# A change to a kernel

A Trainium2 kernel in Tile. Each change is traced through the code before it is run; then its result is given, and at the end why.

## The inputs

From the reference program:

~~~python
D_MODEL = 1024
BATCH = 1
SEQ = 2048
DEPTH = 1
GRID_W = 64
CTX_LEN = 256
N_MIXERS = 2
N_A_LAYERS = (DEPTH + N_MIXERS - 1) // N_MIXERS
N_B_LAYERS = DEPTH // N_MIXERS
EPS = 1e-6
HG_EXPAND = 128
HG_HEADS = D_MODEL // HG_EXPAND
HG_DK = HG_EXPAND
HG_DV = D_MODEL // HG_HEADS
HG_F = HG_HEADS * HG_DK
CHUNK = 64
D_RNN = D_MODEL
LRU_BLOCKS = 4
LRU_BW = D_RNN // LRU_BLOCKS
LRU_CONV_W = 4
LRU_C = 8.0
D_FF = 2816
FFN_CONV_W = 3
kernel_name = "hybrid_hgrn2_rglru_convffn_prefix_dit"
_drawn_inputs = setup_inputs
def setup_inputs(seed: int = 0) -> dict:
    key = jax.random.key(seed)
    ks = iter(jax.random.split(key, 32))
    nrm = lambda shape, s: jax.random.normal(next(ks), shape, jnp.float32) * s
    D = D_MODEL
    a0 = jax.random.uniform(next(ks), (N_B_LAYERS, 2, D_RNN), jnp.float32, 0.9, 0.999)
    sig = a0 ** (1.0 / LRU_C)
    lam = jnp.log(sig) - jnp.log1p(-sig)
    return {
        "x": nrm((BATCH, SEQ, D), 1.0),
        "c": nrm((BATCH, D), 1.0),
        "ctx": nrm((BATCH, CTX_LEN, D), 1.0),
        "c_ctx": nrm((D,), 1.0),
        "w_ada": nrm((DEPTH, D, 6 * D), D ** -0.5),
        "b_ada": nrm((DEPTH, 6 * D), 0.02),
        "norm_g": 1.0 + nrm((DEPTH, 2, D), 0.02),
        "hg_w_in": nrm((N_A_LAYERS, D, 5 * D), D ** -0.5),
        "hg_lb_logits": nrm((N_A_LAYERS + 1, 2, HG_F), 0.1),
        "hg_gnorm": 1.0 + nrm((N_A_LAYERS, HG_DV), 0.02),
        "hg_w_out": nrm((N_A_LAYERS, D, D), D ** -0.5),
        "lru_w_in": nrm((N_B_LAYERS, D, 2 * D_RNN), D ** -0.5),
        "lru_conv_w": nrm((N_B_LAYERS, LRU_CONV_W, D_RNN), LRU_CONV_W ** -0.5),
        "lru_conv_b": nrm((N_B_LAYERS, D_RNN), 0.02),
        "lru_wa": nrm((N_B_LAYERS, 2, LRU_BLOCKS, LRU_BW, LRU_BW), LRU_BW ** -0.5),
        "lru_ba": nrm((N_B_LAYERS, 2, D_RNN), 0.02),
        "lru_wx": nrm((N_B_LAYERS, 2, LRU_BLOCKS, LRU_BW, LRU_BW), LRU_BW ** -0.5),
        "lru_bx": nrm((N_B_LAYERS, 2, D_RNN), 0.02),
        "lru_lambda": lam,
        "lru_w_out": nrm((N_B_LAYERS, D_RNN, D), D_RNN ** -0.5),
        "ffn_w_up": nrm((DEPTH, D, 2 * D_FF), D ** -0.5),
        "ffn_conv_w": nrm((DEPTH, FFN_CONV_W, 2 * D_FF), FFN_CONV_W ** -0.5),
        "ffn_conv_b": nrm((DEPTH, 2 * D_FF), 0.02),
        "ffn_w_down": nrm((DEPTH, D_FF, D), D_FF ** -0.5),
        "final_g": 1.0 + nrm((D,), 0.02),
    }
def setup_inputs(seed=0):
    import zlib
    import numpy as np
    out = dict(_drawn_inputs(seed))
    spreads = {}
    factors = {'ctx': 8.0,
     'c_ctx': 6.804,
     'norm_g': 3.368,
     'hg_lb_logits': 8.0,
     'hg_gnorm': 4.748,
     'ffn_conv_b': 5.261,
     'final_g': 2.82}
    for name, (base, spread) in spreads.items():
        noise = np.random.default_rng([zlib.crc32(name.encode()), seed]).standard_normal(out[name].shape)
        drawn = base * np.exp(spread * noise) if base else spread * noise
        out[name] = __import__('jax').numpy.asarray(drawn.astype(out[name].dtype))
    for name, factor in factors.items():
        out[name] = (out[name] * factor).astype(out[name].dtype)
    return out
~~~

## The kernel

This version passes the check below. Parts that the changes do not touch are left out, as marked.

~~~python
import heapq
import numpy as np
from contextlib import ExitStack
import concourse.bass as bass
import concourse.tile as tile
import concourse.bacc as bacc
from concourse import mybir
from concourse.bass_utils import run_bass_kernel_spmd
F32 = mybir.dt.float32
F32R = mybir.dt.float32r
BF16 = mybir.dt.bfloat16
U32 = mybir.dt.uint32
AF = mybir.ActivationFunctionType
OP = mybir.AluOpType
AX = mybir.AxisListType
PSUM = bass.MemoryType.PSUM
DRAM = bass.MemoryType.DRAM
D = 1024
T = 2048
TC = 256
NH = 8
KT = 8
NT = T // 128
# ... lines 24 to 26 left out
HALF = T // 2
HT = NT // 2
# ... lines 29 to 32 left out
UT = 4
NS = 4 * UT
SEG = 33
def body(ctx, tc, a, out):
    nc = tc.nc
    pe, act, dve, pool, sp = nc.tensor, nc.scalar, nc.vector, nc.gpsimd, nc.sync
    cst = ctx.enter_context(tc.tile_pool(name="cst", bufs=1))
    dr = ctx.enter_context(tc.tile_pool(name="dr", bufs=1, space=DRAM))
    m_rows = [dr.tile([1, D], F32, name=f"m_row{i}") for i in range(4)]
    stash = [dr.tile([128, 4, NH, 128], F32, name=f"stash{i}") for i in range(NT)]
    lat_d = [dr.tile([128, D], F32, name=f"lat{i}") for i in range(NT)]
    vec = cst.tile([128, V_N], F32, name="vec")
    sp.dma_start(vec, a["vecs"])
    ident = cst.tile([128, 128], F32, name="ident")
    pool.memset(ident, 1.0)
    pool.affine_select(out=ident, in_=ident, pattern=[[-1, 128]], compare_op=OP.is_equal,
                       fill=0.0, base=0, channel_multiplier=1)
    def small(name, shape=(128, 8), dt=F32):
        return cst.tile(list(shape), dt, name=name)
    mhalf = small("mhalf")
    pool.memset(mhalf, -0.5)
    def rms_scale(dst, ss, n, width):
        dve.tensor_scalar(dst, ss, 1.0 / width, EPS, OP.mult, OP.add)
        pool.tensor_tensor(dst, dst, mhalf[:, 0:n], OP.pow)
    def split(h, l, src):
        act.activation(h, src, AF.Copy)
        dve.tensor_tensor(l, src, h.bitcast(F32), OP.subtract)
# ... lines 60 to 64 left out
    decb = small("decb", (128, NH, NT))
    def pool_(stack, name, bufs=1, **kw):
        return stack.enter_context(tc.tile_pool(name=name, bufs=bufs, reuse_waits="tile", **kw))
    def is_late(h, t):
        return h == NH - 1 and t == NT - 1
    def normalize(xt, junk, stp, on_act=False):
        ss = stp.tile([128, 1], F32, name="ss", tag="ss", bufs=2)
        rs = stp.tile([128, 1], F32, name="rs", tag="rs", bufs=2)
        act.activation(junk, xt, AF.Square, accum_out=ss)
        rms_scale(rs, ss, 1, D)
        if on_act:
            act.activation(xt, xt, AF.Copy, scale=rs)
        else:
            dve.tensor_scalar(xt, xt, rs, None, OP.mult)
    def transpose_mod(xt, hm, g, psp, A, B, tag, bufs, on_act):
        tp = psp.tile([128, 4, 128], F32, name="tp", tag=tag, bufs=bufs)
        for j in range(4):
            k = g * 4 + j
            pe.transpose(tp[:, j, :], xt[:, k * 128:(k + 1) * 128], ident)
        for j in range(4):
            k = g * 4 + j
            if on_act:
                act.activation(hm[:, k, :], tp[:, j, :], AF.Identity, bias=B[:, k:k + 1],
                               scale=A[:, k:k + 1])
            else:
                dve.tensor_scalar(hm[:, k, :], tp[:, j, :], A[:, k:k + 1], B[:, k:k + 1],
                                  OP.mult, OP.add)
    ch = ctx.enter_context(ExitStack())
    rawp = pool_(ch, "rawp", 2)
# ... lines 94 to 100 stand in the diff
    fix = pool_(c1, "fix")
    gp = pool_(c1, "gp", 2)
    xp = pool_(c1, "xp")
    def place(i, shape, dt, name):
        return hp.tile(shape, dt, name=name, tag=f"place{i}", bufs=1)
    TOK = [128, UT, 2, 4, 128]
    tok = {}
    tok_d = [[dr.tile(TOK, F32, name=f"tok{u}{kh}") for kh in range(2)] for u in range(2)]
    cxt = hq.tile([128, 2, 2, 2, 4, 128], F32R, name="cxt", tag="cxt", bufs=1)
# ... lines 110 to 113 left out
    def put_tok(hm, t, kh):
        src = hm[:, 4 * kh:4 * kh + 4]
        j = t % UT
        if t < 0:
            b = cxt[:, kh, t + 2]
            split(b[:, 0], b[:, 1], src)
        elif t < HT:
            b = block(t // UT, kh)[:, j]
            split(b[:, 0], b[:, 1], src)
        else:
            b = xp.tile([128, 2, 4, 128], F32R, name="stg", tag="stg", bufs=1)
            split(b[:, 0], b[:, 1], src)
            sp.dma_start(tok_d[t // UT - 2][kh][:, j], b.bitcast(F32))
    def x_tile(xt, t):
        src, r = (a["x"], t) if t >= 0 else (a["ctx"], t + 2)
        sp.dma_start(xt, src[r * 128:(r + 1) * 128])
    def load_w(h, ty):
        raw = rawp.tile([128, D], F32, name="raw", tag="raw")
        sp.dma_start(raw, a["w_in"][h, ty])
        w = wp.tile([128, 2, KT, 128], F32R, name="w", tag="w")
        split(w[:, 0], w[:, 1], raw.rearrange("p (k n) -> p k n", k=KT))
        return w
    def new_hm():
        return xp.tile([128, KT, 128], F32, name="hm", tag="hm", bufs=1)
    def load_x(xt, t, hm=None):
        x_tile(xt, t)
        junk = hm.rearrange("p k n -> p (k n)") if hm is not None else \
            xp.tile([128, D], F32, name="junk", tag="stg", bufs=1)
        normalize(xt, junk, gp, on_act=True)
    HEAD0 = (2, 1, 3, 0)
    staged = {}
    with ExitStack() as c0:
# ... lines 146 to 148 left out
        ada = [place(i, [128, 4, D], F32, "wada") for i in range(4)]
        def early_x(t):
            tag = ("ke", "ke", "kd", "qp", "qp", "qi", "qi")[t + 2]
            staged[t] = gp.tile([128, D], F32, name="x0", tag=tag, bufs=1 if tag == "kd" else 2)
            load_x(staged[t], t)
        act.activation(sil, vec[:, V_C:V_C + 16], AF.Sigmoid)
        dve.tensor_tensor(sil, sil, vec[:, V_C:V_C + 16], OP.mult)
        for k in range(KT):
            for i in range(2):
                n = 2 * k + i
                wt = ada[n // 4][:, n % 4]
                (sp if i else act).dma_start(
                    wt, a["w_ada"][k * 128:(k + 1) * 128, i * D:(i + 1) * D])
                for n in range(2):
                    pe.matmul(mps[2 * i + n], silv[:, k, :], wt[:, n * 512:(n + 1) * 512],
                              start=k == 0, stop=k == KT - 1)
# ... lines 165 to 167 left out
        m2 = [gp.tile([2, 512], F32, name="m2", tag="qg"[n // 2], bufs=2) for n in range(4)]
        for n in range(4):
            ada_done = act.activation(m2[n], mps[n], AF.Copy)
        mt = p0s.tile([128, 16, 2], F32, name="mt")
        for j in range(16):
            pe.transpose(mt[:, j, :], m2[j // 4][:, j % 4 * 128:(j % 4 + 1) * 128],
                         ident[0:2, 0:2])
        for i in (1, 0):
            dve.tensor_tensor(B1[i], mt[:, 0:8, i], vec[:, V_BA:V_BA + 8], OP.add)
            dve.tensor_tensor(A1[i], mt[:, 8:16, i], vec[:, V_BA + 8:V_BA + 16], OP.add)
            dve.scalar_tensor_tensor(A1[i], A1[i], 1.0, vec[:, V_NG:V_NG + 8], OP.add, OP.mult)
        hms = [new_hm(),
               xp.tile([128, KT, 128], F32, name="hm", tag="xt", bufs=1),
               gp.tile([128, KT, 128], F32, name="hm", tag="S", bufs=1)]
        for g in range(2):
            for j, hm in enumerate(hms):
                t = j - 2
                m = 0 if t >= 0 else 1
                transpose_mod(staged[t], hm, g, p0s, A1[m], B1[m], "tr", 3, (g + j) % 2)
# ... lines 187 to 192 left out
        lbw = gp.tile([128, 2, 128], F32, name="lbw", tag="so", bufs=2)
# ... lines 194 to 200 left out
        pool.tensor_tensor(e2f, eb, e2f, OP.pow)
        dve.tensor_tensor(mx, e2[:, 0], e2[:, 1], OP.add)
        dve.reciprocal(mx, mx)
        dve.tensor_tensor(lb, e2[:, 0], mx, OP.mult)
        dve.tensor_tensor(oml, e2[:, 1], mx, OP.mult)
    def gate_row(g, i, bias_col, p=rawp):
        sp.dma_start(g, m_rows[i].to_broadcast([128, D]))
        b = p.tile([128, D], F32, name="raw", tag="raw")
# ... lines 209 to 220 stand in the diff
            n = 128 // blk
            pool.affine_select(out=m, in_=m, pattern=[[-blk, n], [0, blk]],
                               compare_op=OP.is_ge, fill=0.0, base=0, channel_multiplier=1)
            pool.affine_select(out=m, in_=m, pattern=[[blk, n], [0, blk]],
                               compare_op=OP.is_ge, fill=0.0, base=blk - 1, channel_multiplier=-1)
        mf, mb = [fix.tile([128, 1, 128], F32, name=n) for n in ("mf", "mb")]
        for m, s in ((mf, 1), (mb, -1)):
            pool.memset(m, 1.0)
# ... lines 229 to 234 left out
        masks = [m.bitcast(U32).to_broadcast([128, UT, 128]) for m in (mb, mf)]
        scs = [ps.tile([128, UT, 128], F32, name=f"sc{d}", tag=f"sc{d}", bufs=1)
# ... lines 237 to 251 left out
        clock = [0]
        agenda = []
        def at(when, f):
            heapq.heappush(agenda, (when, len(asked), f))
            asked.append(when)
# ... lines 257 to 260 left out
        def tick():
            clock[0] += 1
            run(clock[0])
        def acc(z, w, rs):
            for k in range(KT):
                r = rs[k // 4]
# ... lines 267 to 269 left out
                pe.matmul(z, w[:, 1, k], h, start=False, stop=k == KT - 1, skip_group_check=True)
                tick()
        def project(w, u):
            n = 2 if u is None else UT
            z = ps.tile([128, n, 128], F32, name="z", tag="pj", bufs=3)
            acc(z, w, [cxt[:, kh] if u is None else tok[u, kh] for kh in range(2)])
            return z
        def make_tok(t, xt=None):
            got = [xt]
            hms = []
            def load():
                got[0] = xp.tile([128, D], F32, name="xt", tag="xt", bufs=1)
                hms.append(new_hm())
                load_x(got[0], t, hms[0])
            def put(g):
                if not hms:
                    hms.append(new_hm())
                transpose_mod(got[0], hms[0], g, ps, A1[0], B1[0], "tr", 1, g)
# ... lines 288 to 290 left out
        def gates(d, h, u, z):
            ns = 8 if u is None else NS
            F = Fs[1 if u is None else u][:, d, 0:ns, 1:SEG]
            zv = z.rearrange("p j (c t) -> p (j c) t", t=32)
            act.activation(F, zv[:, :, 31::-1] if d else zv, AF.Sigmoid)
            j = (1 - d) * NH + h
            act.activation(F, F, AF.Identity, bias=lb[:, j:j + 1], scale=oml[:, j:j + 1])
        def swish(z, tag):
            x = gp.tile([128, UT, 128], F32, name=tag, tag=tag, bufs=2)
            act.activation(x, z, AF.Sigmoid)
            dve.tensor_tensor(x, z, x, OP.mult)
            return x
        def factors(h, u, t0, q):
# ... lines 304 to 306 left out
            S = gp.tile([128, 2, NS, SEG], F32, name="S", tag="S", bufs=1)[:, :, 0:ns]
            flat = lambda x: x.rearrange("p c t -> p (c t)")
            for d in range(2):
                dve.tensor_tensor_scan(flat(S[:, d]), flat(F[:, d]), flat(d1[:, 0:ns]), 0.0,
                                       OP.mult, OP.max)
            def mid(name, shape=(2, NS, 32), bufs=2):
                return gp.tile([128, *shape], F32, name=name, tag=name, bufs=bufs)
# ... lines 314 to 322 left out
            pool.tensor_tensor(pre[:, :, :, 2], pre[:, :, :, 1], tot[:, :, :, 1], OP.mult)
            pool.tensor_tensor(pre[:, :, :, 3], pre[:, :, :, 2], tot[:, :, :, 2], OP.mult)
            pool.tensor_tensor(sd, pre[:, :, :, 3], tot[:, :, :, 3], OP.mult)
            pool.tensor_copy(suf[:, :, :, 2], tot[:, :, :, 3])
            pool.tensor_tensor(suf[:, :, :, 1], suf[:, :, :, 2], tot[:, :, :, 2], OP.mult)
            pool.tensor_tensor(suf[:, :, :, 0], suf[:, :, :, 1], tot[:, :, :, 1], OP.mult)
            TBf = TB.rearrange("p r s g -> p r (s g)")
            def scaled(dst, src, w):
                w = w[..., None].to_broadcast(list(w.shape) + [32])
                dve.tensor_tensor(dst, src, w, OP.mult)
# ... lines 333 to 336 left out
            pool.tensor_copy(decb[:, h, t0:t0 + nt], sd[:, 0])
# ... lines 338 to 341 left out
            for d in range(2):
                Fr = flat(F[:, d])[:, ::-1]
                dve.tensor_tensor_scan(Fr, Fr, flat(d1)[:, ::-1], 1.0, OP.mult, OP.max)
# ... lines 345 to 348 left out
            dve.tensor_tensor(qp[:, 0], qv, F[:, 0, :, 1:SEG], OP.mult)
            dve.tensor_tensor(qp[:, 1], qv, F[:, 1, :, 32:0:-1], OP.mult)
# ... lines 351 to 359 left out
            def halves(x, first):
                c = x[:, 0, first]
                step, inner = (32, [1, 32]) if len(x.shape) > 3 else (1, [0, 32])
                return bass.AP(tensor=c.tensor, offset=c.offset,
                               ap=[list(c.ap[0]), [(NS + 1 - 2 * first) * step, 2],
                                   [2 * step, NS // 2], inner])
            dve.tensor_tensor(halves(qp, 1), halves(qp, 1), halves(rt, 1), OP.mult)
            kd = mid("kd", bufs=1)
            scaled(kd, ke, TBf[:, 0:4:3])
            dve.tensor_tensor(halves(ke, 0), halves(ke, 0), halves(rt, 0), OP.mult)
            return kd, sd, ke, qp, qi, qm, km
        def turned(kd, s0, n):
            tr = ps.tile([128, n, 2, 128], F32, name="tr", tag="tr")
            for i in range(n):
                for d in range(2):
                    pe.transpose(tr[:, i, d], kd[:, d, 4 * (s0 + i):4 * (s0 + i) + 4], ident)
            kt = gp.tile([128, 2, 2, 128], F32, name="kt", tag="kt", bufs=2)
            act.activation(kt[:, 0:n], tr, AF.Copy)
            return kt
        def values(z, n):
            vt = gp.tile([128, UT, 128], F32, name="vt", tag="vt", bufs=1)
            act.activation(vt[:, 0:n], z, AF.Copy)
            v = gp.tile([128, UT, 128], F32, name="v", tag="v", bufs=2)
            def turn():
                tr = ps.tile([128, n, 128], F32, name="tr", tag="tr")
                for i in range(n):
                    pe.transpose(tr[:, i], vt[:, i], ident)
                act.activation(v[:, 0:n], tr, AF.Copy)
            return v, turn
        def context_state(h, kd, sd, v):
            kt = turned(kd, 0, 2)
            kv = ps.tile([128, 2, 2, 128], F32, name="kv", tag="kv")
            for s in range(2):
                for d in range(2):
                    pe.matmul(kv[:, d, s], kt[:, s, d], v[:, s], start=True, stop=True)
            kb = gp.tile([128, 2, 128], F32, name="kb", tag="sk", bufs=2)
            act.activation(kb, kv[:, 0], AF.Copy)
            dve.tensor_copy(Sf[:, h], kv[:, 1, 0])
            dve.scalar_tensor_tensor(Sf[:, h], Sf[:, h], sd[:, 1, 1:2], kv[:, 1, 1],
                                     OP.mult, OP.add)
            dve.scalar_tensor_tensor(Sb[:, h], kb[:, 1], sd[:, 0, 0:1], kb[:, 0],
                                     OP.mult, OP.add)
        def unit_steps(h, t0, made):
            kd, sd, ke, qp, qi, qm, km = made
            kts, states, vs = [], [], []
            at_ = gp.tile([128, UT, 128], F32, name="at", tag="at", bufs=2)
            q_ = act if h == NH - 1 and t0 == NT - UT else sp
            def scores():
# ... lines 408 to 410 left out
                kts.append(turned(kd, 0, 2))
                for s in range(UT):
                    for j in range(4):
                        qc = slice(2 - j // 2 * 2, 4 - j // 2 * 2)
                        score(0, s, km[:, s, j], j, qm[:, s, qc], qc)
                    for d in range(2):
                        for j in range(4):
                            qc = slice(j // 2 * 2, j // 2 * 2 + 2) if j % 2 == 1 - d \
                                else slice(j, j + 1)
                            score(d, s, ke[:, d, 4 * s + j], j,
                                  qp[:, d, 4 * s + qc.start:4 * s + qc.stop], qc)
                kts.append(turned(kd, 2, 2))
                for d in range(2):
                    dve.copy_predicated(ABs[d], masks[d], scs[d])
                dve.tensor_tensor(at_, *ABs, OP.add)
            def stepped(p):
                if p == 0:
                    states.append(gp.tile([128, UT - 1, 128], F32, name="states", tag="states",
                                          bufs=1))
                kt, v = kts[p], vs[0]
                st = [Sf[:, h]] + [states[0][:, i] for i in range(UT - 1)] + [Sf[:, h]]
                kv = ps.tile([128, 2, 2, 128], F32, name="kv", tag="kv")
                for d in (1, 0):
                    for i in range(2):
                        pe.matmul(kv[:, d, i], kt[:, i, d], v[:, 2 * p + i], start=True, stop=True)
                for i in range(2):
                    s = 2 * p + i
                    dve.scalar_tensor_tensor(st[s + 1], st[s], sd[:, 1, s:s + 1], kv[:, 1, i],
                                             OP.mult, OP.add)
                sk = gp.tile([128, 2, 128], F32, name="sk", tag="sk", bufs=2)
# ... lines 441 to 448 stand in the diff
                    s, t = 2 * p + i, t0 + 2 * p + i
                    q_.dma_start(stash[t][:, 0, h], sk[:, i])
                    sp.dma_start(stash[t][:, 1, h],
                                 qi[:, 0, 4 * s:4 * s + 4].rearrange("p g t -> p (g t)"))
            def outputs(p):
                v = vs[0]
                st = [Sf[:, h]] + [states[0][:, i] for i in range(UT - 1)]
                o = ps.tile([128, 2, 128], F32, name="o", tag="o")
                for i in range(2):
                    s = 2 * p + i
                    pe.matmul(o[:, i], qi[:, 1, 4 * s:4 * s + 4], st[s], start=True, stop=False)
                    pe.matmul(o[:, i], at_[:, s], v[:, s], start=False, stop=True)
                so = gp.tile([128, 2, 128], F32, name="so", tag="so", bufs=2)
# ... lines 462 to 468 stand in the diff
            def second():
                outputs(0)
                stepped(1)
            return scores, (vs.append, lambda: stepped(0), second, lambda: outputs(1))
# ... lines 473 to 479 stand in the diff
        spare = []
        def spare_raw():
            if not spare:
                spare.extend([hq.tile([128, 4, D], F32, name="spare", tag="cxt", bufs=1), 0])
            spare[1] += 1
            return spare[0][:, (spare[1] - 1) % 4]
        ones = small("ones", (128, 1))
        pool.memset(ones, 1.0)
        def ada_rest():
            for i in range(4):
                acc_ = xp.tile([128, D], F32, name="acc", tag="xt", bufs=1)
                c = (2 + i) * D
                for k in range(KT):
                    raw = spare_raw()
                    sp.dma_start(raw, a["w_ada"][k * 128:(k + 1) * 128, c:c + D])
                    if k == 0:
                        dve.tensor_scalar(acc_, raw, sil[:, k:k + 1], None, OP.mult)
                    else:
                        dve.scalar_tensor_tensor(acc_, raw, sil[:, k:k + 1], acc_, OP.mult, OP.add)
                    if k < KT - 1:
                        yield
                row = spare_raw()[0:1]
                for n in range(2):
                    z = ps.tile([1, 512], F32, name="z", tag="pj", bufs=3)
                    pe.matmul(z, ones, acc_[:, n * 512:(n + 1) * 512], start=True, stop=True)
                    act.activation(row[:, n * 512:(n + 1) * 512], z, AF.Copy)
                sp.dma_start(m_rows[i], row)
                yield
        g1s = []
        def gate1():
# ... lines 510 to 525 stand in the diff
            def weight(ty):
                if ty not in w:
                    w[ty] = load_w(h, ty)
                return w[ty]
            t0 = [HT * g, HT * g + UT]
            first = g == h == 0
            made, vs, qs = {}, {}, {}
            if g == 0:
                for d in range(2):
                    gates(d, h, None, project(weight(2 - d), None))
                ckd, csd = factors(h, None, None, None)
                cv, turn = values(project(weight(3), None), 2)
                at(clock[0] + 2, turn)
                at(clock[0] + 6, lambda: context_state(h, ckd, csd, cv))
            def gate(u):
                for d in range(2):
                    gates(d, h, u, project(weight(2 - d), u))
            def query(u, after):
                q = swish(project(weight(0), u), "q")
                scores, made[u] = unit_steps(h, t0[u], factors(h, u, t0[u], q))
                at(clock[0] + after, scores)
            def value(u, after):
                v, turn = values(project(weight(3), u), UT)
                made[u][0](v)
                at(clock[0] + 2, turn)
                if after:
                    finish(u, after)
            def finish(u, after):
                for f, dt in zip(made[u][1:], after):
                    at(clock[0] + dt, f)
            def out_gate(u):
                keep_gate(h, t0[u], swish(project(weight(4), u), "g"))
# ... lines 558 to 565 left out
                out_gate(0)
                out_gate(1)
                return
            gate(0)
            query(0, 16)
            gate(1)
            last = g == 1 and h == NH - 1
            query(1, 13 if last else 14)
# ... lines 574 to 584 stand in the diff
            out_gate(1)
        for t in range(1, 5):
            for i, f in enumerate(make_tok(t, staged[t])):
                at(2 + 4 * (t - 1) + 2 * i, f)
        for t in range(5, 8):
            for i, f in enumerate(make_tok(t)):
                at(20 + 10 * (t - 5) + 3 * i, f)
        for g in range(2):
            for h in range(NH):
                if g == 0 and 2 <= h < 6:
                    for n in range(2):
                        for i, f in enumerate(make_tok(HT + 2 * (h - 2) + n)):
                            at(clock[0] + 8 + 44 * n + 8 * i, f)
                if g == 1 and h == 0:
                    for u in range(2):
                        for kh in range(2):
                            del tok[u, kh]
                            sp.dma_start(block(u, kh).bitcast(F32), tok_d[u][kh])
                if g == 1 and h < NH - 1:
# ... lines 604 to 616 stand in the diff
    sh2, sc2 = small("sh2"), small("sc2")
    def mrow_T(i):
        return m_rows[i].rearrange("o (k p) -> p (o k)", p=128)
    sp.dma_start(sh2, mrow_T(1))
    sp.dma_start(sc2, mrow_T(2))
    dve.tensor_tensor(B2, sh2, vec[:, V_BA + 24:V_BA + 32], OP.add)
    dve.tensor_tensor(A2, sc2, vec[:, V_BA + 32:V_BA + 40], OP.add)
    dve.scalar_tensor_tensor(A2, A2, 1.0, vec[:, V_NG + 8:V_NG + 16], OP.add, OP.mult)
# ... lines 625 to 647 left out
    def split_w(p, src, tag, bufs):
        w = p.tile([128, 2, 4, 128], F32R, name="w", tag=tag, bufs=bufs)
        split(w[:, 0], w[:, 1], src)
# ... lines 651 to 653 left out
    PLACE_Q = {"T1": "ghl", "T2": "kq"}
    ghl2 = qp.tile([128, 2, 2, KT, 128], F32R, name="ghl", tag="ghl", bufs=1)
    ogs2 = qp.tile([128, 2, 2, NH, 128], F32, name="og", tag="og", bufs=1)
    kqs2 = qp.tile([128, 2, 2, NH, 128], F32, name="kq", tag="kq", bufs=1)
    raws = {}
    def raw_up(b):
        if not raws:
            raws["tile"] = qp.tile([128, 4, 2, 4, 128], F32, name="raw", tag="og", bufs=1)
# ... lines 662 to 664 left out
        sp.dma_start(r.rearrange("p i k n -> p (i k n)"), a["w_up"][b])
# ... lines 666 to 672 left out
    def load_rhs(half, n):
        if half == 0 or n not in EARLY:
            rhs[n] = rhs_tile(n)
            sp.dma_start(rhs[n].bitcast(F32), rhs_d[half][n])
    class Pair:
        def __init__(self, half, c):
            self.half, self.c, self.w = half, c, {}
        def load(self):
            self.raw = [raw_up(b) for b in (self.c, NFF + self.c)]
            self.src = {"A11": self.raw[0][:, 0], "A12": self.raw[0][:, 1]}
        def sums(self, eng, s1, s2):
            (a11, a12), (a21, a22) = [[r[:, i] for i in range(2)] for r in self.raw]
            eng.tensor_tensor(s1, a21, a22, OP.add)
            eng.tensor_tensor(s2, s1, a11, OP.subtract)
            self.src = {"A11": a11, "A12": a12, "A21": a21, "A22": a22, "S1": s1, "S2": s2}
        def sums_in_place(self):
# ... lines 689 to 691 left out
            act.activation(v["A11"], v["S1"], AF.Copy)
            self.src = {"S3": v["A21"], "S4": v["A12"], "S1": v["A11"], "A22": v["A22"]}
        def split(self, n, w=None):
            if n in self.w:
                return
            if n == "S3" and n not in self.src:
                s3 = self.src["A21"]
                pool.tensor_tensor(s3, self.src["A11"], s3, OP.subtract)
                self.src[n] = s3
            if n == "S4" and n not in self.src:
                s2 = self.src["S2"]
                pool.tensor_tensor(s2, self.src["A12"], s2, OP.subtract)
                self.src[n] = s2
            if w is None:
                w = wp.tile([128, 2, 4, 128], F32R, name="w", tag="w", bufs=RING)
            split(w[:, 0], w[:, 1], self.src[n])
            self.w[n] = w
    begun, behind = [], []
    first = [Pair(1, q) for q in range(2)]
    def mixer_out(c3):
        wn = pool_(c3, "wn", 2)
        wk = pool_(c3, "wk", 2)
# ... lines 714 to 779 stand in the diff
            rs = wn.tile([128, 1], F32, name="rs", tag="rs")
            act.activation(xn, lat, AF.Square, accum_out=ss)
            return (lambda: rms_scale(rs, ss, 1, D),
                    lambda: None,
                    lambda: dve.tensor_scalar(xn, lat, rs, None, OP.mult))
        odd, last_put = [], []
        def put(n, t, src):
            half, j = t // HT, t % HT // 2
            if half == 1 and n in EARLY:
                split(rhs[n][:, j, 0], rhs[n][:, j, 1], src)
                return
            if t:
                w = split_w(rawp, src, "raw", 2)
                (sp if t > 1 else act).dma_start(rhs_d[half][n][:, j], w.bitcast(F32))
                return
            w = last_put.pop(0)
            split(w[:, 0], w[:, 1], src)
            act.dma_start(rhs_d[half][n][:, j], w.bitcast(F32))
        def norm2(t, xn, on_act=True):
            hm = wn.tile([128, KT, 128], F32, name="hm", tag="hm", bufs=3)
            for g in range(2):
                transpose_mod(xn, hm, g, ps, A2, B2, "tr", 4, on_act)
            a, b = hm[:, 0:4], hm[:, 4:8]
            if t % 2:
# ... lines 804 to 807 left out
                odd.append(hm)
                return
            hm1 = odd.pop()
            a1, b1 = hm1[:, 0:4], hm1[:, 4:8]
            dve.tensor_tensor(a1, a1, a, OP.subtract)
            dve.tensor_tensor(b1, b1, a1, OP.subtract)
            put("B11", t, a)
            put("B21", t, b)
            put("T1", t, a1)
# ... lines 817 to 834 stand in the diff
            lat = wn.tile([128, D], F32, name="lat", tag="lat")
            sp.dma_start(lat, a["x"][t * 128:(t + 1) * 128])
            return lat
        def turn():
            gs.append(heads_T(t - 1))
            if t > 1:
                load_stash(3, 1, t - 2)
            if t > 2:
                load_stash(2, 1, t - 3)
        next_lat = load_lat(NT - 1)
        for t in range(NT - 1, -1, -1):
            lat = next_lat
            steps = ()
# ... lines 848 to 854 stand in the diff
                    f()
# ... lines 856 to 864 stand in the diff
                    p.load()
            if t == 0:
                for q, p in enumerate(first):
                    p.split("A11", hp.tile([128, 2, 4, 128], F32R, name="w", tag=("Sf", "Sb")[q],
# ... lines 869 to 874 stand in the diff
                norm2(t + 1, xn)
            sp.dma_start(lat_d[t], lat)
            prev = lat
        xn = wn.tile([128, D], F32, name="xn", tag="xn", bufs=1)
        steps = norm_steps(prev, xn)
        for f in steps:
            f()
        pl = [place(i, [128, 4, 2, 4, 128], F32R, "w") for i in range(3)]
        last_put.extend([pl[1][:, i] for i in (2, 3)] + [pl[2][:, i] for i in range(3)])
        for q, p in enumerate(first):
            p.split("A12", pl[0][:, q])
        for q, p in enumerate(first):
            p.sums(dve, *[pl[1][:, q, i].bitcast(F32) for i in range(2)])
        for q, p in enumerate(first):
            p.split("S2", pl[0][:, 2 + q])
        al = []
        for q, p in enumerate(first):
            z = ps.tile([128, HJ, 128], F32, name="z", tag="y")
            acc_mm(z, p.w.pop("A11"), rhs["B11"], True)
            u2 = h2p.tile([128, HJ, 128], F32, name="u2", tag="u2", bufs=2)
            act.activation(u2, z, AF.Copy)
            al.append((z, u2))
        for q, p in enumerate(first):
            z, u2 = al[q]
            acc_mm(z, p.w.pop("A12"), rhs["B21"], False)
            ug = u_tile(h2p, "g")
            act.activation(cols(ug, 0), z, AF.Copy)
            begun.append((u2, ug))
            if q == 0:
                behind.append(tc.cur_priority)
                norm2(0, xn)
        for q, p in enumerate(first):
            u2, _ = begun[q]
            z = ps.tile([128, HJ, 128], F32, name="z", tag="oi")
            acc_mm(z, p.w.pop("S2"), rhs["T2"], True)
            dve.tensor_tensor(u2, u2, z, OP.add)
# ... lines 911 to 914 left out
    wp = pool_(ctx, "wp")
    fa, fr, fp = [ctx.enter_context(ExitStack()) for _ in range(3)]
    rp = pool_(fr, "rp", side="right")
    wk = pool_(fa, "wka", 2)
    ps = pool_(fp, "psa", 2, space=PSUM)
    RING = NFF // 2
    LOOK = RING - 2
    bnd = wk.tile([128, 2 * NFF, 2], F32, name="bnd", bufs=1)
    class Middle:
        def __init__(self, pair, ug, uv):
            self.p, self.r = pair, {}
            half = pair.half
            self.n = slice(1, HALF) if half else slice(0, HALF + 1)
# ... lines 928 to 936 left out
        def tap(self, i, k):
# ... lines 938 to 940 left out
            if k == 1:
                self.edges(i)
                self.r[i] = wk.tile([128, UW], F32, name="r", tag=f"r{i}")
                act.activation(self.r[i][:, n], x, AF.Identity, scale=cw,
                               bias=conv[:, V_CB + b:V_CB + b + 1])
            else:
                r = self.r[i][:, n]
                dve.scalar_tensor_tensor(r, x, cw, r, OP.mult, OP.add)
                if i == 0 and k == 2:
                    act.activation(r, r, AF.Silu)
        def out(self):
            n = self.n
            g, v = self.r[0][:, n], self.r[1][:, n]
            dve.tensor_tensor(v, g, v, OP.mult)
# ... lines 955 to 958 left out
            sp.dma_start(m1[:, j0:j0 + HJ], vt[:, 1])
            if self.p.half:
                sp.dma_start(m0[:, j0, 1:], v[:, 1:128])
                sp.dma_start(m0[:, j0 + 1:j0 + HJ], vt[:, 0, 1:])
            else:
                sp.dma_start(m0[:, 0:HJ], vt[:, 0])
                sp.dma_start(m0[:, HJ, 0:1], v[:, HALF:HALF + 1])
# ... lines 966 to 980 left out
    def b_block(i, j, c, raw):
        r = (i * NC + c) * 128
        sp.dma_start(raw, a["w_down"][r:r + 128, j * 512:(j + 1) * 512])
        return raw
    def a_block(i, k, c, raw):
        sp.dma_start(raw, m_d[i][k][:, c].rearrange("p j n -> p (j n)"))
        return raw
    def right_split(s, src):
        w = wp.tile([128, 2, 512], F32R, name="wd", tag="w", bufs=RING)
        split(w[:, 0], w[:, 1], src)
# ... lines 991 to 999 left out
    def down_begin(i):
        if i == 2:
            for k in range(2):
                r = raw_down().rearrange("p (n c) -> p n c", n=2)
                first_raw.extend(b_block(0, 0, 2 * k + n, r[:, n]) for n in range(2))
        if i == 6:
            for c in range(2):
                first_raw.append(a_block(0, 0, c, raw_down()))
# ... lines 1008 to 1013 left out
        if 12 <= i:
            split(*lefts[i - 12], first_raw[i - 8])
# ... lines 1016 to 1019 left out
    for q, (u2, ug) in enumerate(begun):
        u2s[q], ugs[q] = u2, ug
    def prepare(g):
# ... lines 1023 to 1025 left out
        for p in pairs[:q + 1]:
            if id(p) not in loaded:
                loaded.add(id(p))
                p.load()
                p.sums(pool, *[wk.tile([128, 4, 128], F32, name=n, tag=n) for n in ("s1", "s2")])
        pairs[q].split(LEFT[n])
# ... lines 1032 to 1035 left out
    with tc.high_priority(offset=tc.cur_priority - behind[0]):
# ... lines 1037 to 1040 left out
    for g, (half, s, n, q, pairs) in enumerate(todo):
        prepare(g + LOOK)
        if pending:
            pending.pop(0)()
        w, r = pairs[q].w.pop(LEFT[n]), rhs[n]
        if n == "B11":
            z = bank["a", q] = ps.tile([128, HJ, 128], F32, name="za", tag="za")
            acc_mm(z, w, r, True)
            u2s[q] = h2p.tile([128, HJ, 128], F32, name="u2", tag="u2", bufs=2)
            act.activation(u2s[q], z, AF.Copy)
        elif n == "T2":
            z = ps.tile([128, HJ, 128], F32, name="zb", tag="zb")
# ... lines 1053 to 1087 left out
    ps = pool_(fb, "psb", 8, space=PSUM)
# ... lines 1089 to 1096 left out
    ST = [128, HT, 512]
    P = h2p.tile(ST, F32, name="P", tag="rB22", bufs=1)
    X = mk.tile(ST, F32, name="X")
    st = {}
    def left_raw():
        return wk.tile([128, HALF], F32, name="lr", tag="lr", bufs=4)
# ... lines 1103 to 1132 left out
    def load_right(s):
# ... lines 1134 to 1139 left out
        raw = []
# ... lines 1141 to 1167 left out
    def residual2(t, dh, v):
        cs = slice(dh * 512, (dh + 1) * 512)
        lat = wk.tile([128, 512], F32, name="latd", tag="latd", bufs=3)
# ... lines 1171 to 1175 left out
        act.activation(sq, v, AF.Square, accum_out=sums[:, dh, t:t + 1])
    def finish(t, vs):
        ss = wk.tile([128, 1], F32, name="ssf", tag="ssf", bufs=2)
        rs = wk.tile([128, 1], F32, name="rsf", tag="rsf", bufs=2)
# ... lines 1180 to 1232 left out
    S = V = None
    for s in range(N):
        ph, c = divmod(s, NC)
        if s == 4:
# ... lines 1237 to 1239 left out
            wk = pool_(fb, "wkb")
            S = wk.tile([128, NC, HT, 128], F32, name="S")
# ... lines 1242 to 1310 left out
~~~

## The check

Each version is built for the chip and then run in the instruction-level simulator with its race detector on. The run must end, and the outputs must be finite and agree with the reference within bounds. A version can fail by a data race, a semaphore race, a deadlock, NaN or inf, wrong values, a read of memory that it has not written, or a refusal by the build. The simulator fills memory that was never written with NaN and refuses most reads of bytes that still belong to an earlier tile. Tile gives a tile its slot at its first write; tiles of one tag take their slots in the order in which the code first writes them, while other ready work may be reordered; a deadlock over slots is found when the kernel is built.

## Change 1, to the kernel above

~~~diff
--- before.py
+++ after.py
@@ -94,7 +94,6 @@
     hp = pool_(ch, "hp")
     Sf = hp.tile([128, NH, 128], F32, name="Sf", tag="Sf", bufs=1)
     Sb = hp.tile([128, NH, 128], F32, name="Sb", tag="Sb", bufs=1)
-    late = Sf[:, 0:4]
     c1 = ctx.enter_context(ExitStack())
     wp = pool_(c1, "wp", 4)
     hq = pool_(c1, "hq")
@@ -209,12 +208,48 @@
         sp.dma_start(b, a["b_ada"][:, bias_col:bias_col + D].to_broadcast([128, D]))
         dve.tensor_tensor(g, g, b, OP.add)
     wos = {}
-    marks = []
     def w_out_part(v, k):
         i = 2 * (k // 4) + (v == "l")
         if i not in wos:
             wos[i] = place(i, [128, 4, D], F32R, "wo")
         return wos[i][:, k % 4]
+    q4s = [slice(q4 * 4, (q4 + 1) * 4) for q4 in range(2)]
+    def heads_core(kq, o_, t, oi_tile, small_tile, between=()):
+        between = list(between)
+        ss, rs = small_tile("ss8"), small_tile("rs8")
+        ois = []
+        for hs in q4s:
+            oi = oi_tile()
+            for j in range(4):
+                h = hs.start + j
+                pe.matmul(oi[:, j], kq[:, 1, h], Sb[:, h], start=True, stop=True)
+            ois.append(oi)
+        for hs, oi in zip(q4s, ois):
+            o = o_[:, hs]
+            dve.tensor_tensor(o, o, oi, OP.add)
+            if between:
+                between.pop(0)()
+            act.activation(oi, o, AF.Square)
+        for h in range(NH):
+            dve.scalar_tensor_tensor(Sb[:, h], Sb[:, h], decb[:, h, t:t + 1],
+                                     kq[:, 0, h], OP.mult, OP.add)
+        for hs, oi in zip(q4s, ois):
+            dve.tensor_reduce(ss[:, hs], oi, AX.X, OP.add)
+        if between:
+            between.pop(0)()
+        rms_scale(rs, ss, NH, 128)
+        o = o_[:, 0:4]
+        dve.tensor_tensor(o, o, rs[:, 0:4, None].to_broadcast([128, 4, 128]), OP.mult)
+        for h in range(4, NH):
+            act.activation(o_[:, h], o_[:, h], AF.Copy, scale=rs[:, h:h + 1])
+    def heads_turn(o_, g_, gh, gl, tp_tile):
+        for hs in q4s:
+            tp = tp_tile()
+            for j in range(4):
+                pe.transpose(tp[:, j], o_[:, hs.start + j], ident)
+            dve.tensor_tensor(tp, tp, g_[:, hs], OP.mult)
+            split(gh[:, hs], gl[:, hs], tp)
+    first_out = []
     def mixer_scan():
         ps = pool_(c1, "ps", space=PSUM)
         def in_block(m, blk):
@@ -441,8 +476,8 @@
                 n = 2
                 if is_late(h, t0 + 2 * p + 1):
                     n = 1
-                    act.activation(late[:, 0], kv[:, 0, 1], AF.Copy)
-                    pool.tensor_copy(late[:, 1],
+                    act.activation(tops[0][:, 0, h], kv[:, 0, 1], AF.Copy)
+                    pool.tensor_copy(tops[0][:, 1, h],
                                      qi[:, 0, 4 * UT - 4:].rearrange("p g t -> p (g t)"))
                 act.activation(sk[:, 0:n], kv[:, 0, 0:n], AF.Copy)
                 for i in range(n):
@@ -462,7 +497,7 @@
                 n = 2
                 if is_late(h, t0 + 2 * p + 1):
                     n = 1
-                    act.activation(late[:, 2], o[:, 1], AF.Copy)
+                    act.activation(tops[0][:, 2, h], o[:, 1], AF.Copy)
                 act.activation(so[:, 0:n], o[:, 0:n], AF.Copy)
                 for i in range(n):
                     q_.dma_start(stash[t0 + 2 * p + i][:, 2, h], so[:, i])
@@ -473,7 +508,7 @@
         def keep_gate(h, t0, g):
             for i in range(UT):
                 if is_late(h, t0 + i):
-                    pool.tensor_copy(late[:, 3], g[:, i])
+                    pool.tensor_copy(tops[0][:, 3, h], g[:, i])
                 else:
                     (act if h == NH - 1 and t0 >= HT else sp).dma_start(
                         stash[t0 + i][:, 3, h], g[:, i])
@@ -510,16 +545,33 @@
             g1 = xp.tile([128, D], F32, name="g1", tag="xt", bufs=1)
             gate_row(g1, 0, 2 * D)
             g1s.append(g1)
-        wraw = {}
+        wraw, tops = {}, []
         def out_weight(k):
             if k < 4:
                 raw = rawp.tile([128, D], F32, name="raw", tag="raw")
             else:
-                raw = wraw[k] = spare_raw()
+                if k % 2 == 0:
+                    wraw[k, k + 1] = wp.tile([128, 2, D], F32, name="wraw", tag="w")
+                raw = wraw[k // 2 * 2, k // 2 * 2 + 1][:, k % 2]
             sp.dma_start(raw, a["w_out"][k * 128:(k + 1) * 128, :])
             dve.scalar_tensor_tensor(raw, raw, vec[:, V_GN:V_GN + 1], g1s[0], OP.mult, OP.mult)
             if k < 4:
                 split(w_out_part("h", k), w_out_part("l", k), raw)
+        def load_top():
+            tops.append(hq.tile([128, 4, NH, 128], F32, name="top", tag="cxt", bufs=1))
+            sp.dma_start(tops[0][:, :, 0:NH - 1], stash[NT - 1][:, :, 0:NH - 1])
+        banks = ["sc0", "sc1"]
+        def last_heads():
+            heads_core(tops[0], tops[0][:, 2], NT - 1,
+                       lambda: ps.tile([128, 4, 128], F32, name="oi", tag=banks.pop(0), bufs=1),
+                       lambda n: gp.tile([128, NH], F32, name=n, tag=n, bufs=1))
+        def last_turn():
+            gh = hp.tile([128, KT, 128], F32R, name="gh", tag="Sf", bufs=1)
+            gl = rawp.tile([128, KT, 128], F32R, name="gl", tag="raw")
+            first_out.append((gh, gl))
+            banks.extend(["kv", "tr"])
+            heads_turn(tops[0][:, 2], tops[0][:, 3], gh, gl,
+                       lambda: ps.tile([128, 4, 128], F32, name="tp", tag=banks.pop(0), bufs=1))
         rest = ada_rest()
         def head(g, h):
             w = head0 if g == h == 0 else {}
@@ -574,11 +626,11 @@
             value(0, (4, 7, 10) if last else (5, 9, 13))
             if last:
                 value(1, (3, 5, 7))
-                marks.append(tc.cur_priority)
+                at(clock[0] + 9, last_heads)
                 out_gate(0)
-                marks.append(tc.cur_priority)
-                for k in range(4):
-                    at(clock[0] + 2 * k, lambda k=k: out_weight(k))
+                weight(4)
+                for n, k in enumerate((4, 5, 6, 7, 0, 1, 2, 3)):
+                    at(clock[0] + n, lambda k=k: out_weight(k))
             else:
                 out_gate(0)
                 value(1, (5, 9, 13))
@@ -604,13 +656,13 @@
                     for i in range(5):
                         at(clock[0] + 4 + 16 * i, lambda: next(rest, None))
                 if g == 1 and h == NH - 1:
+                    load_top()
                     at(clock[0] + 4, gate1)
-                    for k in range(4, KT):
-                        at(clock[0] + 4 * k, lambda k=k: out_weight(k))
                 head(g, h)
         run(1 << 30)
+        last_turn()
         for k in range(4, KT):
-            split(w_out_part("h", k), w_out_part("l", k), wraw[k])
+            split(w_out_part("h", k), w_out_part("l", k), wraw[k // 2 * 2, k // 2 * 2 + 1][:, k % 2])
     mixer_scan()
     c1.close()
     A2, B2 = small("A2"), small("B2")
@@ -714,66 +766,31 @@
         ps = pool_(c3, "ps2", 2, space=PSUM)
         def load_stash(i, n, t):
             v = kqs2[:, t % 2] if i == 0 else ogs2[:, i - 2:i - 2 + n, t % 2]
-            w = NH - 1 if is_late(NH - 1, t) else NH
-            if w < NH:
-                act.activation(v[:, :, w], late[:, i:i + n], AF.Copy)
-            sp.dma_start(v[:, :, 0:w], stash[t][:, i:i + n, 0:w])
+            sp.dma_start(v, stash[t][:, i:i + n])
         def outs(t):
             return ogs2[:, 0, t % 2]
         def gates(t):
             return ogs2[:, 1, t % 2]
         def heads(t, between=()):
-            if 0 < t < NT - 1:
+            if t:
                 load_stash(0, 2, t - 1)
             kq, o_ = kqs2[:, t % 2], outs(t)
-            between = list(between)
-            ss = wk.tile([128, NH], F32, name="ss8", tag="ss8")
-            rs = wk.tile([128, NH], F32, name="rs8", tag="rs8")
-            q4s = [slice(q4 * 4, (q4 + 1) * 4) for q4 in range(2)]
-            ois = []
-            for hs in q4s:
-                oi = ps.tile([128, 4, 128], F32, name="oi", tag="oi")
-                for j in range(4):
-                    h = hs.start + j
-                    pe.matmul(oi[:, j], kq[:, 1, h], Sb[:, h], start=True, stop=True)
-                ois.append(oi)
-            for hs, oi in zip(q4s, ois):
-                o = o_[:, hs]
-                dve.tensor_tensor(o, o, oi, OP.add)
-                if between:
-                    between.pop(0)()
-                act.activation(oi, o, AF.Square)
-            for h in range(NH):
-                dve.scalar_tensor_tensor(Sb[:, h], Sb[:, h], decb[:, h, t:t + 1],
-                                         kq[:, 0, h], OP.mult, OP.add)
-            for hs, oi in zip(q4s, ois):
-                dve.tensor_reduce(ss[:, hs], oi, AX.X, OP.add)
-            if between:
-                between.pop(0)()
-            rms_scale(rs, ss, NH, 128)
-            o = o_[:, 0:4]
-            dve.tensor_tensor(o, o, rs[:, 0:4, None].to_broadcast([128, 4, 128]), OP.mult)
-            for h in range(4, NH):
-                act.activation(o_[:, h], o_[:, h], AF.Copy, scale=rs[:, h:h + 1])
+            heads_core(kq, o_, t, lambda: ps.tile([128, 4, 128], F32, name="oi", tag="oi"),
+                       lambda n: wk.tile([128, NH], F32, name=n, tag=n), between)
         def heads_T(t):
             gh, gl = [ghl2[:, t % 2, i] for i in range(2)]
-            for q4 in range(2):
-                hs = slice(q4 * 4, (q4 + 1) * 4)
-                tp = ps.tile([128, 4, 128], F32, name="tp", tag="tr", bufs=4)
-                for j in range(4):
-                    pe.transpose(tp[:, j], outs(t)[:, q4 * 4 + j], ident)
-                dve.tensor_tensor(tp, tp, gates(t)[:, hs], OP.mult)
-                split(gh[:, hs], gl[:, hs], tp)
+            heads_turn(outs(t), gates(t), gh, gl,
+                       lambda: ps.tile([128, 4, 128], F32, name="tp", tag="tr", bufs=4))
             return gh, gl
-        def residual(n, lat, gh, gl, between=None):
+        def residual(n, lat, gh, gl, between={}):
             cs = slice(n * 512, (n + 1) * 512)
             y = ps.tile([128, 512], F32, name="y", tag="y")
             for k in range(KT):
                 pe.matmul(y, gh[:, k], w_out_part("h", k)[:, cs], start=k == 0, stop=False)
                 pe.matmul(y, gh[:, k], w_out_part("l", k)[:, cs], start=False, stop=False)
                 pe.matmul(y, gl[:, k], w_out_part("h", k)[:, cs], start=False, stop=k == KT - 1)
-                if k == 1 and between:
-                    between()
+                if k in between:
+                    between[k]()
             dve.tensor_tensor(lat[:, cs], lat[:, cs], y, OP.add)
         def norm_steps(lat, xn):
             ss = wn.tile([128, 1], F32, name="ss", tag="ss")
@@ -817,18 +834,10 @@
             put("T2", t, b1)
             dve.tensor_tensor(b, b, b1, OP.subtract)
             put("T4", t, b)
-        with tc.high_priority(offset=tc.cur_priority - marks[0]):
-            load_stash(0, 2, NT - 1)
-            load_stash(2, 1, NT - 1)
-        with tc.high_priority(offset=tc.cur_priority - marks[1]):
-            heads(NT - 1)
         load_stash(0, 2, NT - 2)
-        load_stash(3, 1, NT - 1)
-        load_stash(2, 1, NT - 2)
-        gs = [heads_T(NT - 1)]
-        heads(NT - 2)
-        load_stash(3, 1, NT - 2)
+        load_stash(2, 2, NT - 2)
         load_stash(2, 1, NT - 3)
+        gs = [first_out[0]]
         sp.dma_start(conv[:, 0:V_CN], a["conv"])
         prev = None
         def load_lat(t):
@@ -848,7 +857,7 @@
             if prev is not None:
                 xn = wn.tile([128, D], F32, name="xn", tag="xn", bufs=1)
                 steps = norm_steps(prev, xn)
-            if t > 1:
+            if 1 < t < NT - 1:
                 heads(t - 2, steps)
             else:
                 for f in steps:
@@ -856,9 +865,11 @@
             if t:
                 next_lat = load_lat(t - 1)
             g = gs.pop(0)
-            residual(0, lat, *g, between=turn if 0 < t < NT - 1 else None)
             if t == NT - 1:
-                turn()
+                residual(0, lat, *g, between={3: lambda: heads(t - 1)})
+                heads(t - 2)
+            else:
+                residual(0, lat, *g, between={1: turn} if t else {})
             if t == 1:
                 load_rhs(1, "T2")
                 for p in first:
@@ -869,6 +880,8 @@
                                            bufs=1))
                 norm2(1, xn)
             residual(1, lat, *g)
+            if t == NT - 1:
+                turn()
             if t == 0:
                 load_rhs(1, "T1")
             if prev is not None and t:
~~~

### Trace

1. Hunks in order.
 (a) `late = Sf[:, 0:4]` is removed.
 (b) `marks` is removed; `heads_core`, `heads_turn` and `first_out` are added, with buffers handed in.
 (c) In `stepped`, the late pieces go to `tops[0][:, 0, h]` and `tops[0][:, 1, h]`.
 (d) In `outputs`, the late piece goes to `tops[0][:, 2, h]`.
 (e) In `keep_gate`, it goes to `tops[0][:, 3, h]`.
 (f) `wraw` moves to pool `wp`, tag `w`. `load_top` (pool `hq`, tag `cxt`), `last_heads` (PSUM tags `sc0`, `sc1`) and `last_turn` (tags `Sf`, `raw`, `kv`, `tr`) are new.
 (g) In `head`, `last_heads` is queued at +9 and the `out_weight` calls are reordered.
 (h) In the head loop, `load_top()` is called before the last head; `last_turn()` follows the final `run`.
 (i) In `mixer_out`, `load_stash` loses its late branch and `heads`/`heads_T` become wrappers.
 (j) The prologue takes `gs = [first_out[0]]`, and `heads(14)` moves into trip t = 15.

2. Hunks (a) and (c) to (e): does `tops[0]` exist when the late writes run? `is_late` needs h = 7, t = 15. `load_top()` runs before `head(1, 7)`, so the list holds its tile. Sizes: [128, 4, 8, 128] F32 is 16384 bytes per partition, the same as `cxt` (2·2·2·4·128·4) and `spare` (4·1024·4). The slot does not grow.

3. Is `spare` finished by then? `ada_rest` yields 4·8 = 32 times, and heads 0 to 6 of g = 1 queue 7·5 = 35 `next` calls, the last of each head at +68. Ten projections of 8 ticks make a head of 80 ticks, so all calls run. The new `out_weight` no longer calls `spare_raw`. The slot is released before `top` is written, which the tile release orders.

4. What does `load_top` read? `sp.dma_start(tops[0][:, :, 0:NH - 1], stash[NT - 1][:, :, 0:NH - 1])` takes all four kinds of `stash[15]` for heads 0 to 6. Who has written those by the point where the code issues this load? The writers are `q_.dma_start(stash[t][:, 0, h], sk[:, i])`, `sp.dma_start(stash[t][:, 1, h], ...)` in `stepped`, `q_.dma_start(stash[...][:, 2, h], so[:, i])` in `outputs`, and `keep_gate`. For t = 15, t0 = 12 (unit 1), so p = 1: `stepped(1)` and `outputs(1)`.

5. These are not called in line. `finish` does `at(clock[0] + dt, f)` for the functions `stepped(0)`, `second` and `outputs(1)`. For head 6, `last` is false, so `value(1, (5, 9, 13))` is used. Let c be the clock after that value's projection: `turn` is due at c+2, `stepped(0)` at c+5, `second` (which holds `stepped(1)`) at c+9, `outputs(1)` at c+13.

6. How far does the clock go before head 6 returns? After `value(1, (5, 9, 13))` comes only `out_gate(1)`: one `project`, whose `acc` calls `tick()` once per k for KT = 8. The clock ends at c+8. The body of `run` is left out; its call `run(clock[0])` passes the present clock, and the final `run(1 << 30)` is the drain, so entries due at c+9 and c+13 stay in the heap.

7. Check on earlier heads. Head 0 leaves its c+9 and c+13 entries to run in head 1's first 5 ticks, which is harmless. Likewise heads 1 to 5 are complete long before head 7. So `stash[15][:, :, 0:6]` is written at the time of `load_top`, and `stash[15][:, 3, 6]` too, since `keep_gate` sits in `out_gate(1)`.

8. Now the boundary 6 to 7. At g = 1, h = 7 the `if g == 1 and h < NH - 1` block is skipped, and `load_top()` runs at clock c+8, with no tick between. The load therefore stands in the code before the writes of `stash[15][:, 0, 6]`, `[:, 1, 6]` (tick 1 of head 7) and `[:, 2, 6]` (tick 5).

9. Could Tile still order the load after those writes? It takes dependences from the access history in code order: the load comes first, so the later writes wait for the load, not the reverse. Nothing is unordered, so this is no race. `stash` is one tile per t with `bufs=1` and a distinct name, and no printed line writes head 6's kinds 0 to 2 of `stash[15]` earlier. The load reads 3·128 fp32 per partition of DRAM that was never written.

10. Are those bytes used? `last_heads` multiplies by `kq[:, 1, h]`, adds into `o_[:, hs]` and folds `kq[:, 0, h]` into Sb for every h, 6 included. Nothing writes `tops[0][:, 0:3, 6]` between the load and `last_heads`; only h = 7 is written directly. NaN would follow into the output unless the read itself is refused first.

11. Rest of the last head. `value(1, (3, 5, 7))` finishes `outputs(1)` at +7 and `last_heads` is due at +9, so `tops[0][:, 0:3, 7]` is written first. `out_gate(0)` takes 8 ticks, so it falls in `out_gate(1)`. Tags `sc0`, `sc1` hold the score tiles, whose last reads are `copy_predicated`, earlier.

12. `last_turn` runs after the drain, so `keep_gate`'s `tops[0][:, 3, 7]` is present. `gh` takes Sf's slot, 4096 bytes as before, after the last reader. `gl` is in `rawp`, which belongs to `ch` and outlives `c1.close()`. The multiply `tp, tp, g_` has one PSUM input, which the Trainium skill's PSUM page allows. `pool.tensor_copy` into `tops` touches SBUF only.

13. `wraw` is [128, 2, 1024] F32, 8192 bytes, the size of `w` in tag `w`. k = 4 and 6 make the pairs (4, 5), (6, 7), and the final split looks them up under the same keys.

14. `mixer_out`, t = 15: `heads(14)` at k = 3 uses kq slot 0 and outs slot 0, loaded in the prologue, and loads kq 13 into slot 1. `heads(13)` uses slot 1, with outs 13 loaded. `turn` then does `heads_T(14)` and loads gates 13 and outs 12. At t = 14, `heads(12)` finds both; at t = 1, `turn` does `heads_T(0)` and loads nothing. This order closes.

15. Forecast: one fault is met, on every schedule, because it lies in code order. `load_top` copies head 6's state, query and output for tile 15 before they are stored. It should first be met as a read of unwritten DRAM; the same bytes would show as NaN if the copy itself were let through.

Verdict before the run: it reads memory that it has not written, or goes out of bounds (chance of passing: 6 in 100).

### Result

The version produced NaN or inf.

~~~text
NonfiniteError: stash15_79 has 49152 nan elements, 10.714285714285714%
~~~

## Trying a fix

Steps 8 and 9 found this: `stash15` is the source that `load_top` copies. The 49152 NaN elements are 128·3·128, head 6's kinds 0 to 2, and 10.714% is 3 of the 4·7 head blocks read. The load must follow head 6's queued `outputs(1)`.

~~~diff
--- before.py
+++ after.py
@@ -657,5 +657,5 @@
                         at(clock[0] + 4 + 16 * i, lambda: next(rest, None))
                 if g == 1 and h == NH - 1:
-                    load_top()
+                    at(clock[0] + 8, load_top)
                     at(clock[0] + 4, gate1)
                 head(g, h)
~~~

Head 6's last stores fall due at ticks 1 and 5 of head 7, so a load queued for tick 8 follows them in code and waits for them. The late writes into `tops[0]` come many ticks later, so the list is filled by then. No tile or byte is added. The left-out body of `run`, and a fault in `last_heads` or `last_turn` that the NaN hid, remain the risks. Chance of passing: 85 in 100.

The patched version passed the check.

The run confirms that the queued load meets stored data and that nothing else fails in the simulator; the patched version was not run on a chip. This cures the fault: the stores now precede the copy in the code. Tick 8 leaves three ticks beyond `outputs(1)`, so the load is merely issued a little later in head 7. `last_heads` and `last_turn` passed with it, but no run tested them alone.

## Why change 1 failed

Tile takes dependences between accesses of one tile in the order in which the code issues them, so a store still waiting in the agenda cannot hold back a load issued before it. In the kernel before the change, `mixer_out` loaded tile 15 after `run(1 << 30)` had drained the agenda.

A chip would be harmed too (not run): the load fetches whatever DRAM held, and `last_heads` uses it for head 6.

The trace in hindsight. The forecast was right on the cause; steps 4 to 9 decided it. Step 15 was right on the place, the source of the load, but it expected a report of a read of unwritten DRAM first, and NaN only if the copy were let through.

The class in the verdict was wrong: the simulator fills unwritten memory with NaN, and the message counts those elements, so the result stands as NaN or inf.

Step 6 rested on the left-out body of `run`; the exact NaN share and the one-line repair bear out its reading. The patched version keeps everything checked in steps 11 to 14, and the simulator met no fault there.

To carry over. When a load is moved into a loop whose stores are queued on a software clock, compare the clock at the load with the due time of every queued store to the bytes that the load reads, because Tile orders by the order in which the code issues the accesses.
